# A change to a kernel

A Trainium2 kernel in Tile. Each change is traced through the code before it is run; then its result is given, and at the end why.

## The inputs

From the reference program:

~~~python
D_MODEL = 1024
BATCH = 1
SEQ = 512
DEPTH = 2
GRID_W = 64
CTX_LEN = 256
D_MIX = D_MODEL
CONV_W = D_MIX // 4
CONV_GROUPS = 4
CONV_K = 31
GLA_W = D_MIX // 4
GLA_HEADS = 4
GLA_DV = GLA_W // GLA_HEADS
GLA_DK = GLA_DV // 2
GLA_RANK = 16
GLA_GATE_NORM = 16.0
GLA_CHUNK = 64
ATT_W = D_MIX - CONV_W - GLA_W
HEAD_DIM = 64
N_HEADS = ATT_W // HEAD_DIM
N_KV_HEADS = 2
Q_BLOCK = 128
ROPE_BASE = 10000.0
ROT_FREQS = HEAD_DIM // 4
D_FF = 2816
N_MOD = 9
EPS = 1e-6
IN_SIZES = (CONV_W, CONV_W, GLA_HEADS * GLA_DK, GLA_HEADS * GLA_DK, GLA_W, GLA_W,
            GLA_RANK, GLA_RANK, ATT_W, N_KV_HEADS * HEAD_DIM, N_KV_HEADS * HEAD_DIM)
IN_WIDTH = sum(IN_SIZES)
kernel_name = "hymba_style_conv_gla_gqa_macaron_dit"
_drawn_inputs = setup_inputs
def setup_inputs(seed: int = 0) -> dict:
    key = jax.random.key(seed)
    ks = jax.random.split(key, 20)
    nrm = lambda k, shape, s: jax.random.normal(k, shape, jnp.float32) * s
    D = D_MODEL
    return {
        "x": nrm(ks[0], (BATCH, SEQ, D), 1.0),
        "c": nrm(ks[1], (BATCH, D), 1.0),
        "ctx": nrm(ks[2], (BATCH, CTX_LEN, D), 1.0),
        "c_ctx": nrm(ks[3], (D,), 1.0),
        "w_ada": nrm(ks[4], (DEPTH, D, N_MOD * D), 0.5 * D ** -0.5),
        "b_ada": nrm(ks[5], (DEPTH, N_MOD * D), 0.02),
        "g_norm": 1.0 + nrm(ks[6], (DEPTH, 3, D), 0.02),
        "w_ffn_in": nrm(ks[7], (DEPTH, 2, D, 2 * D_FF), D ** -0.5),
        "w_ffn_out": nrm(ks[8], (DEPTH, 2, D_FF, D), D_FF ** -0.5),
        "w_in": nrm(ks[9], (DEPTH, D, IN_WIDTH), D ** -0.5),
        "w_out": nrm(ks[10], (DEPTH, D_MIX, D), D_MIX ** -0.5),
        "w_dw": nrm(ks[11], (DEPTH, CONV_K, CONV_W), CONV_K ** -0.5),
        "b_dw": nrm(ks[12], (DEPTH, CONV_W), 0.02),
        "conv_norm_g": 1.0 + nrm(ks[13], (DEPTH, CONV_W), 0.02),
        "conv_norm_b": nrm(ks[14], (DEPTH, CONV_W), 0.02),
        "w_gla_gate": nrm(ks[15], (DEPTH, 2, GLA_RANK, GLA_HEADS * GLA_DK), GLA_RANK ** -0.5),
        "b_gla_gate": nrm(ks[16], (DEPTH, 2, GLA_HEADS * GLA_DK), 0.1),
        "gla_norm_g": 1.0 + nrm(ks[17], (DEPTH, GLA_HEADS, GLA_DV), 0.02),
        "q_norm_g": 1.0 + nrm(ks[18], (DEPTH, HEAD_DIM), 0.02),
        "k_norm_g": 1.0 + nrm(ks[19], (DEPTH, HEAD_DIM), 0.02),
    }
def setup_inputs(seed=0):
    import zlib
    import numpy as np
    out = dict(_drawn_inputs(seed))
    spreads = {}
    factors = {'ctx': 2.811,
     'g_norm': 6.318,
     'b_dw': 43.465,
     'conv_norm_g': 64.0,
     'conv_norm_b': 64.0,
     'b_gla_gate': 8.0,
     'gla_norm_g': 8.0,
     'q_norm_g': 8.0,
     'k_norm_g': 8.0}
    for name, (base, spread) in spreads.items():
        noise = np.random.default_rng([zlib.crc32(name.encode()), seed]).standard_normal(out[name].shape)
        drawn = base * np.exp(spread * noise) if base else spread * noise
        out[name] = __import__('jax').numpy.asarray(drawn.astype(out[name].dtype))
    for name, factor in factors.items():
        out[name] = (out[name] * factor).astype(out[name].dtype)
    return out
~~~

## The kernel

This version passes the check below. Parts that the changes do not touch are left out, as marked.

~~~python
import itertools
from contextlib import ExitStack
import concourse.bass as bass
import concourse.tile as tile
from concourse import mybir
from concourse._compat import with_exitstack
F32 = mybir.dt.float32
F32R = mybir.dt.float32r
I32 = mybir.dt.int32
AF = mybir.ActivationFunctionType
ALU = mybir.AluOpType
AX = mybir.AxisListType
PSUM = bass.MemoryType.PSUM
P = 128
D = 1024
KT = D // P
NX = 512
NCT = 256
T = NX + NCT
DEPTH = 2
FT = 22
N_MOD = 9
CONV_K = 31
EPS = 1e-6
TOKW = 416
O_BADA = 0
O_GN = 72
O_WDW = O_GN + 24
O_BDW = O_WDW + 62
O_CNG = O_BDW + 2
O_CNB = O_CNG + 2
O_GLG = O_CNB + 2
O_QN = O_GLG + 2
O_KN = O_QN + 1
O_WG = O_KN + 1
CSTW = O_WG + 256
G_ID = 0
G_CEN = 128
G_UF = 256
G_UB = 384
G_SF = 512
G_SB = 640
G_COS = 768
G_SIN = 1280
G_HM = 1792
G_SEL = 1796
G_ONE = 1798
GLBW = 1800
SEGX = (0, NX)
SEGC = (NX, NCT)
SLOTS = {"A": 8, "B": 6, "C": 4, "D": 2, "E": 5, "F": 3, "G": 4, "v": 1, "q": 2, "m": 2}
@with_exitstack
def backbone_kernel(ctx: ExitStack, tc: tile.TileContext, xT_d, cT_d, wada_d, w1_d, w2_d, wt_d, wk_d, wo_d,
                    cst_d, glb_d, out_d):
    nc = tc.nc
    const = ctx.enter_context(tc.tile_pool(name="const", bufs=1))
    wp = ctx.enter_context(tc.tile_pool(name="wp", bufs=1))
    hp = ctx.enter_context(tc.tile_pool(name="hp", bufs=8))
    sp = ctx.enter_context(tc.tile_pool(name="sp", bufs=1))
    sm = ctx.enter_context(tc.tile_pool(name="sm", bufs=4))
    big = ctx.enter_context(tc.tile_pool(name="big", bufs=2, space=PSUM))
    sml = ctx.enter_context(tc.tile_pool(name="sml", bufs=2, space=PSUM))
    park = ctx.enter_context(tc.tile_pool(name="park", bufs=1, space=bass.MemoryType.DRAM))
    glb = const.tile([P, GLBW], F32, name="glb")
    cst = [const.tile([P, CSTW], F32, name=f"cst{l}") for l in range(DEPTH)]
    mods = [const.tile([P, 2, N_MOD * KT], F32, name=f"mods{l}") for l in range(DEPTH)]
    gs = [const.tile([P, 2, 3 * KT], F32, name=f"gs{l}") for l in range(DEPTH)]
    spad = const.tile([P, KT, 32], F32, name="spad")
    cT = const.tile([P, KT, 2], F32, name="cT")
    ident = glb[:, G_ID:G_ID + P]
    ones = glb[:, G_ONE:G_ONE + 1]
    sel2 = glb[:, G_SEL:G_SEL + 2]
    uf = [glb[:, G_UF:G_UF + P], glb[:, G_UB:G_UB + P]]
    us = [glb[:, G_SF:G_SF + P], glb[:, G_SB:G_SB + P]]
    cen = glb[:, G_CEN:G_CEN + P]
    cos = glb[:, G_COS:G_COS + NX]
    sin = glb[:, G_SIN:G_SIN + NX]
    hm = glb[:, G_HM:G_HM + 4]
    def slot(tag, name, shape=(P, T), dt=F32):
        return sp.tile(list(shape), dt, tag=tag, name=name, bufs=SLOTS[tag])
    def bigt(name):
        return big.tile([P, 1024], F32, tag="big", name=name)
    def smlt(name, shape=(P, 512), tag="sml"):
        return sml.tile(list(shape), F32, tag=tag, name=name, bufs=2 if tag == "sml" else 1)
    def load_split(src, n=1024):
        r = wp.tile([P, 1024], F32, tag="raw", name="raw", bufs=2)
        nc.sync.dma_start(out=r[:, :n], in_=src)
        hi = wp.tile([P, 1024], F32R, tag="whi", name="whi", bufs=3)
        lo = wp.tile([P, 1024], F32R, tag="wlo", name="wlo", bufs=3)
        nc.scalar.copy(out=hi[:, :n], in_=r[:, :n])
        nc.vector.tensor_tensor(out=lo[:, :n], in0=r[:, :n], in1=hi[:, :n].bitcast(F32), op=ALU.subtract)
        return hi, lo
    def split(hi, lo, src):
        nc.scalar.copy(out=hi, in_=src)
        nc.vector.tensor_tensor(out=lo, in0=src, in1=hi.bitcast(F32), op=ALU.subtract)
    def rsqrt(v, n):
        y = sm.tile([P, 12], F32, tag="rsq_y", name="rsq_y")[:, :n]
        nv = sm.tile([P, 12], F32, tag="rsq_n", name="rsq_n")[:, :n]
        a = sm.tile([P, 12], F32, tag="rsq_a", name="rsq_a")[:, :n]
        nc.vector.tensor_scalar(out=y.bitcast(I32), in0=v.bitcast(I32), scalar1=1, scalar2=None,
                                op0=ALU.logical_shift_right)
        nc.vector.tensor_scalar(out=nv, in0=v, scalar1=-0.5, scalar2=None, op0=ALU.mult)
        nc.vector.tensor_scalar(out=y.bitcast(I32), in0=y.bitcast(I32), scalar1=-1.0,
                                scalar2=float(0x5F3759DF), op0=ALU.mult, op1=ALU.add)
        for _ in range(4):
            nc.vector.tensor_tensor(out=a, in0=y, in1=y, op=ALU.mult)
            nc.vector.tensor_tensor(out=a, in0=a, in1=nv, op=ALU.mult)
            nc.vector.scalar_tensor_tensor(out=y, in0=a, scalar=1.5, in1=y, op0=ALU.add, op1=ALU.mult)
        return y
    def ada(l, m0):
        ms = [m for m in (m0, m0 + 1) if m < N_MOD]
        nj = 2 * len(ms)
        ps = smlt("adaps", tag="ao")
        for k in range(KT):
            for j in range(nj):
                r = slot("G", "adaw", (P, 512))
                nc.sync.dma_start(out=r, in_=wada_d[l, ms[j // 2], k, :, (j % 2) * 512:(j % 2 + 1) * 512])
                nc.tensor.matmul(out=ps[32 * j:32 * j + 32, :], lhsT=spad[:, k, :], rhs=r, start=(k == 0),
                                 stop=(k == KT - 1))
            yield
        sb = slot("F", "adasb", (P, 512))
        nc.scalar.copy(out=sb[:32 * nj], in_=ps[:32 * nj])
        pt = smlt("adapt", (P, 4, P))
        for s in range(4):
            nc.tensor.transpose(out=pt[:, s, :32 * nj], in_=sb[:32 * nj, s * P:(s + 1) * P],
                                identity=ident[:32 * nj, :32 * nj])
        for v in range(2):
            dst = mods[l][:, v, m0 * KT:m0 * KT + 4 * nj]
            nc.vector.tensor_tensor(
                out=dst.rearrange("p (j s) -> p j s", s=4),
                in0=pt[:, :, v:32 * nj:32].rearrange("p s j -> p j s"),
                in1=cst[l][:, O_BADA + m0 * KT:O_BADA + m0 * KT + 4 * nj].rearrange("p (j s) -> p j s", s=4),
                op=ALU.add)
        for m in ms:
            for v in range(2):
                d = mods[l][:, v, m * KT:(m + 1) * KT]
                if m % 3 == 1:
                    nc.vector.scalar_tensor_tensor(
                        out=gs[l][:, v, (m // 3) * KT:(m // 3 + 1) * KT], in0=d, scalar=1.0,
                        in1=cst[l][:, O_GN + (m // 3) * KT:O_GN + (m // 3 + 1) * KT],
                        op0=ALU.add, op1=ALU.mult)
                elif m in (2, 8):
                    nc.vector.tensor_scalar(out=d, in0=d, scalar1=0.5, scalar2=None, op0=ALU.mult)
        yield
    def chain(*gens):
        for g in gens:
            yield from g
    def advance(gen, n=1):
        for _ in range(n):
            if next(gen, StopIteration) is StopIteration:
                return
    xt = [None] * KT
    class Norm:
        def __init__(self, l, j):
            self.l, self.j = l, j
            self.acc = slot("v", "acc")
            self.hh = self.hl = None
        def feed(self, seg, k):
            t0, n = seg
            if k == 0:
                nc.scalar.activation(out=self.acc[:, t0:t0 + n], in_=xt[k][:, t0:t0 + n], func=AF.Square)
                return
            s = slot("F", "sq")
            nc.scalar.activation(out=s[:, :n], in_=xt[k][:, t0:t0 + n], func=AF.Square)
            if k < KT - 1:
                nc.vector.tensor_tensor(out=self.acc[:, t0:t0 + n], in0=self.acc[:, t0:t0 + n], in1=s[:, :n],
                                        op=ALU.add)
            else:
                self.finish(seg, s)
        def finish(self, seg, s):
            l, j = self.l, self.j
            t0, n = seg
            v = 0 if t0 < NX else 1
            nt = n // P
            if self.hh is None:
                self.hh = [hp.tile([P, T], F32R, tag="hh", name=f"hh{k}") for k in range(KT)]
                self.hl = [hp.tile([P, T], F32R, tag="hl", name=f"hl{k}") for k in range(KT)]
            st = smlt("st")
            for t in range(nt):
                nc.tensor.matmul(out=st[:, t:t + 1], lhsT=self.acc[:, t0 + t * P:t0 + (t + 1) * P], rhs=ones,
                                 start=True, stop=False)
                nc.tensor.matmul(out=st[:, t:t + 1], lhsT=s[:, t * P:(t + 1) * P], rhs=ones,
                                 start=False, stop=True)
            var = sm.tile([P, 4], F32, tag="var", name="var")
            nc.vector.tensor_scalar(out=var[:, :nt], in0=st[:, :nt], scalar1=1.0 / D, scalar2=EPS,
                                    op0=ALU.mult, op1=ALU.add)
            r = rsqrt(var[:, :nt], nt)
            rb = smlt("rb")
            for t in range(nt):
                nc.tensor.transpose(out=rb[:, t * P:(t + 1) * P], in_=r[:, t:t + 1].to_broadcast([P, P]),
                                    identity=ident)
            for k in range(KT):
                a = slot("E", "nrm")
                nc.vector.tensor_tensor(out=a[:, :n], in0=xt[k][:, t0:t0 + n], in1=rb[:, :n], op=ALU.mult)
                nc.scalar.activation(out=a[:, :n], in_=a[:, :n], func=AF.Identity,
                                     scale=gs[l][:, v, j * KT + k:j * KT + k + 1],
                                     bias=mods[l][:, v, 3 * j * KT + k:3 * j * KT + k + 1])
                split(self.hh[k][:, t0:t0 + n], self.hl[k][:, t0:t0 + n], a[:, :n])
    def mm3(outs, w, m, segs, first, last):
        for o, (t0, n) in zip(outs, segs):
            nc.tensor.matmul(out=o, lhsT=w[0], rhs=m[0][:, t0:t0 + n], start=first, stop=False)
        for o, (t0, n) in zip(outs, segs):
            nc.tensor.matmul(out=o, lhsT=w[0], rhs=m[1][:, t0:t0 + n], start=False, stop=False)
        for o, (t0, n) in zip(outs, segs):
            nc.tensor.matmul(out=o, lhsT=w[1], rhs=m[0][:, t0:t0 + n], start=False, stop=last)
    def add_gated(l, mod, d, seg, o):
        t0, n = seg
        v = 0 if t0 < NX else 1
        x = xt[d][:, t0:t0 + n]
        nc.vector.scalar_tensor_tensor(out=x, in0=o[:, :n], scalar=mods[l][:, v, mod * KT + d:mod * KT + d + 1],
                                       in1=x, op0=ALU.mult, op1=ALU.add)
    def ffn(l, i, nm, segs, fill, per_up, first_up, after, ends):
        j = 2 * i
        hh, hl = nm.hh, nm.hl
        nt = sum(n for _, n in segs)
        def up(f):
            ps = []
            for t in (f, FT + f):
                whi, wlo = load_split(w1_d[l, i, t])
                p = bigt("up")
                ps.append(p)
                for k in range(KT):
                    ks = slice(k * P, (k + 1) * P)
                    mm3([p[:, t0:t0 + n] for t0, n in segs], (whi[:, ks], wlo[:, ks]), (hh[k], hl[k]), segs,
                        k == 0, k == KT - 1)
            a = slot("E", "sil")
            nc.scalar.activation(out=a[:, :nt], in_=ps[0][:, :nt], func=AF.Silu)
            nc.vector.tensor_tensor(out=a[:, :nt], in0=a[:, :nt], in1=ps[1][:, :nt], op=ALU.mult)
            gh = slot("B", "gh", dt=F32R)
            gl = slot("C", "gl", dt=F32R)
            split(gh[:, :nt], gl[:, :nt], a[:, :nt])
            return gh, gl
        def down_seg(w, g, d, seg):
            t0, n = seg
            o = smlt("dn", tag=("sml" if t0 == 0 else "pj"))
            ds = slice(d * P, (d + 1) * P)
            for q in range(len(w)):
                mm3([o[:, :n]], (w[q][0][:, ds], w[q][1][:, ds]), g[q], [seg], q == 0, q == len(w) - 1)
            add_gated(l, 3 * j + 2, d, seg, o)
        def down(c, g, tail):
            w = [load_split(w2_d[l, i, 2 * c + q]) for q in range(2)]
            if not tail:
                for d in range(KT):
                    for seg in segs:
                        down_seg(w, g, d, seg)
            else:
                for seg in ends:
                    for d in range(KT):
                        down_seg(w, g, d, seg)
                        after(seg, d)
        prev = None
        for c in range(FT // 2):
            g = []
            for q in range(2):
                g.append(up(2 * c + q))
                advance(fill, first_up if c == 0 else per_up)
            if prev is not None:
                down(c - 1, prev, False)
            prev = g
        down(FT // 2 - 1, prev, True)
    PJ = ("pj", "ao")
    SWAP = [(i + 16) % 32 for i in range(32)]
    def col(l, o):
        return cst[l][:, o:o + 1]
    def mix(l, nm, last, new_norm, ends):
        hh, hl = nm.hh, nm.hl
        own = [SEGX] if last else [SEGX, SEGC]
        both = [SEGX, SEGC]
        no = sum(n for _, n in own)
        nto = no // P
        def proj(m, segs, evac, step=KT, tags=PJ):
            whi, wlo = load_split(wt_d[l, m])
            for seg in segs:
                p = smlt("pj", tag=tags[next(flip) % len(tags)])
                for k in range(KT):
                    ks = slice(k * P, (k + 1) * P)
                    mm3([p[:, :seg[1]]], (whi[:, ks], wlo[:, ks]), (hh[k], hl[k]), [seg], k == 0, k == KT - 1)
                    if (k + 1) % step == 0 and k < KT - 1:
                        yield
                evac(p[:, :seg[1]], slice(seg[0], seg[0] + seg[1]))
                yield
        flip = itertools.count()
        def run(gen):
            for _ in gen:
                pass
        def stats(src, nt, st):
            st = st[:, :16].rearrange("p (t h) -> p t h", h=2)
            for t in range(nt):
                nc.tensor.matmul(out=st[:, t, :], lhsT=src[:, t * P:(t + 1) * P], rhs=sel2, start=True, stop=True)
            return st
        def inv_rms(st, nt):
            var = sm.tile([P, 12], F32, tag="var12", name="var12")
            nc.vector.tensor_scalar(out=var[:, :2 * nt], in0=st[:, :nt, :].rearrange("p t h -> p (t h)"),
                                    scalar1=1.0 / 64, scalar2=EPS, op0=ALU.mult, op1=ALU.add)
            return rsqrt(var[:, :2 * nt], 2 * nt)
        def spread(r, nt):
            rb = bigt("spread")
            w = slot("F", "rexp", (P, 12, 64))
            nc.scalar.copy(out=w[:, :2 * nt, :], in_=r.unsqueeze(2).to_broadcast([P, 2 * nt, 64]))
            wv = w.rearrange("p a b -> p (a b)")
            for t in range(nt):
                nc.tensor.transpose(out=rb[:, t * P:(t + 1) * P], in_=wv[:, t * P:(t + 1) * P], identity=ident)
            return rb
        pk = park.tile([P, KT, T], F32, name=f"park{l}", tag=f"park{l}")
# ... lines 305 to 308 left out
        gT = slot("C", "gT", (64, T))
        nc.gpsimd.memset(gT[32:64, :], 1.0)
        tb = [bigt("tok") for _ in range(2)]
        tp = [tb[t // 2][:, 512 * (t % 2):512 * (t % 2) + TOKW] for t in range(4)]
# ... lines 313 to 323 left out
        for t in range(6):
# ... lines 325 to 327 left out
            gk = sm.tile([P, 32], F32, tag="gk", name="gk")
# ... lines 329 to 332 left out
        def vtok(t):
            return vt[t // 3][:, t % 3, :]
# ... lines 335 to 343 left out
        def conv_in(c):
            sg = slot("E", "sg")
            cv.append(slot("E", "cacc"))
            def ev_gate(p, s, sg=sg):
                nc.scalar.activation(out=sg[:, s], in_=p, func=AF.Sigmoid)
            def ev_val(p, s, sg=sg, c=c):
                dst = hx[c][:, 15:15 + NX] if s.start == 0 else hc[:, c, 15:15 + NCT]
                nc.vector.tensor_tensor(out=dst, in0=sg[:, s], in1=p, op=ALU.mult)
            run(proj(2 + 2 + c, own, ev_gate))
            run(proj(2 + c, own, ev_val))
        conv_in(0)
        kT = slot("C", "kT")
        run(proj(1, both, lambda p, s: nc.scalar.copy(out=kT[:, s], in_=p)))
        qT = slot("C", "qT")
        run(proj(0, own, lambda p, s: nc.scalar.activation(out=qT[:, s], in_=p, func=AF.Copy, scale=32 ** -0.5)))
        conv_in(1)
        hi_pri = tc.high_priority(offset=1000)
        hi_pri.__enter__()
        la = [slot("B", f"la{i}", (P, 3, 256)) for i in range(2)]
# ... lines 363 to 373 left out
        def lat(t, d):
            return la[t // 3][:, t % 3, d * P:(d + 1) * P]
        kend = [slot("B", f"kend{i}", (P, 3, 2, P)) for i in range(2)]
        for i in range(2):
# ... lines 378 to 390 left out
        for d in range(2):
# ... lines 392 to 396 left out
            dc = sm.tile([P, 12], F32, tag=f"dec{d}", name=f"dec{d}", bufs=1)
# ... lines 398 to 430 left out
        oT = [slot("D", f"oT{a}") for a in range(2)]
# ... lines 432 to 462 left out
        def rope(x, sh):
            nc.vector.stream_shuffle(out=sh[:, :NX], in_=x[:, :NX], mask=SWAP)
            nc.gpsimd.tensor_tensor(out=sh[:, :NX], in0=sh[:, :NX], in1=sin, op=ALU.mult)
            nc.gpsimd.tensor_tensor(out=x[:, :NX], in0=x[:, :NX], in1=cos, op=ALU.mult)
            nc.vector.tensor_tensor(out=x[:, :NX], in0=x[:, :NX], in1=sh[:, :NX], op=ALU.add)
        def pjt(name):
            return smlt(name, tag=PJ[next(flip) % 2])
        kx = slot("G", "kx")
        tmp = slot("G", "ktmp")
        def ev_k(p, s):
            nc.scalar.activation(out=kx[:, s], in_=p, func=AF.Copy, scale=col(l, O_KN))
            nc.scalar.activation(out=tmp[:, s], in_=p, func=AF.Square)
        run(proj(8, both, ev_k))
        r = inv_rms(stats(tmp, 6, pjt("kst")), 6)
        w = slot("G", "kexp", (P, 12, 64))
        nc.scalar.copy(out=w, in_=r.unsqueeze(2).to_broadcast([P, 12, 64]))
        wv = w.rearrange("p a b -> p (a b)")
        for t0, n in both:
            rb = pjt("krb")
            for t in range(n // P):
                nc.tensor.transpose(out=rb[:, t * P:(t + 1) * P], in_=wv[:, t0 + t * P:t0 + (t + 1) * P],
                                    identity=ident)
            nc.vector.tensor_tensor(out=kx[:, t0:t0 + n], in0=kx[:, t0:t0 + n], in1=rb[:, :n], op=ALU.mult)
        rope(kx, tmp)
        kh = slot("G", "kh", dt=F32R)
        kl = slot("G", "kl", dt=F32R)
        split(kh, kl, kx)
        K2 = []
        for e in range(2):
            pr = []
            for s in (kh, kl):
                t_ = slot("C", "kdup", dt=F32R)
                for g in range(2):
                    nc.gpsimd.dma_start(out=t_[64 * g:64 * g + 64, :], in_=s[64 * e:64 * e + 64, :])
                pr.append(t_)
            K2.append(pr)
        Q2, NRQ = {}, {}
        def queries(m):
            x = slot("G", "qx")
            tmp = slot("G", "qtmp")
            def ev_q(p, s):
                nc.scalar.activation(out=x[:, s], in_=p, func=AF.Copy, scale=col(l, O_QN))
                nc.scalar.activation(out=tmp[:, s], in_=p, func=AF.Square)
            run(proj(9 + m, own, ev_q))
            y = inv_rms(stats(tmp, nto, pjt("qst")), nto)
            r = sm.tile([P, 12], F32, tag=f"rq{m}", name=f"rq{m}", bufs=1)
            nc.vector.tensor_scalar(out=r[:, :2 * nto], in0=y, scalar1=-0.125, scalar2=None, op0=ALU.mult)
            NRQ[m] = r
            rope(x, tmp)
            qh = slot("G", "qh", dt=F32R)
            ql = slot("G", "ql", dt=F32R)
            split(qh[:, :no], ql[:, :no], x[:, :no])
            pr = []
            for e in range(2):
                t_ = slot("B", "qst2", dt=F32R)
                nc.gpsimd.dma_start(out=t_[0:64, :no], in_=qh[64 * e:64 * e + 64, :no])
                nc.gpsimd.dma_start(out=t_[64:128, :no], in_=ql[64 * e:64 * e + 64, :no])
                pr.append(t_)
            Q2[m] = pr
# ... lines 522 to 536 left out
        for a in range(2):
            s_ = slot("E", "sr")
            run(proj(6 + a, own, lambda p, s, s_=s_: nc.scalar.activation(out=s_[:, s], in_=p, func=AF.Silu)))
            sr.append(s_)
        mh = [hp.tile([P, T], F32R, tag="hh", name=f"mh{k}") for k in range(KT)]
        ml = [hp.tile([P, T], F32R, tag="hl", name=f"ml{k}") for k in range(KT)]
        for c in range(2):
            acc = cv[c]
            cp = bigt("cp")
            for t0, n in own:
# ... lines 547 to 564 left out
        pes, pts, sums, aos = {}, {}, {}, {}
        def keys(t):
            ks = both if t < 4 else [SEGC]
            return ks, ks[0][0], sum(n for _, n in ks)
        def scores(m, t, e):
            ks, k0, nk = keys(t)
            if (t, e) == (0, 0):
                sums[m] = sm.tile([P, 12], F32, tag="sums", name="sums", bufs=2)
                aos[m] = slot("D", "ao")
# ... lines 574 to 581 left out
            mn = sm.tile([P, 1], F32, tag="mn", name="mn")
# ... lines 583 to 643 left out
        def out_seg(w, d, seg):
            t0, n = seg
            o = smlt("op", tag=("sml" if t0 == 0 else "pj"))
            for k in range(KT):
                ks = slice(k * P, (k + 1) * P)
                mm3([o[:, :n]], (w[0][:, ks], w[1][:, ks]), (mh[k], ml[k]), [seg], k == 0, k == KT - 1)
            add_gated(l, 5, d, seg, o)
            nx.feed(seg, d)
# ... lines 652 to 657 left out
        for seg in ends:
            for i in range(hold):
                out_seg(ws[i], KT - hold + i, seg)
        return nx
    nc.sync.dma_start(out=cT, in_=cT_d)
    nc.vector.memset(spad, 0.0)
    nc.scalar.activation(out=spad[:, :, 0:2], in_=cT, func=AF.Silu)
    nc.sync.dma_start(out=glb, in_=glb_d)
    for l in range(DEPTH):
        nc.sync.dma_start(out=cst[l], in_=cst_d[l])
    first = ada(0, 0)
    advance(first, 4)
    for k in range(KT):
        xt[k] = slot("A", f"xt{k}")
        nc.sync.dma_start(out=xt[k], in_=xT_d[:, k, :])
    advance(first, 100)
    nm = Norm(0, 0)
    for seg in [SEGX, SEGC]:
        for k in range(KT):
            nm.feed(seg, k)
    HALF = [(0, 256), (256, 256)]
    for l in range(DEPTH):
        last = l == DEPTH - 1
        both = [SEGX, SEGC]
        nxt = Norm(l, 1)
        fill = chain(*[ada(0, m) for m in (2, 4, 6, 8)]) if l == 0 else iter(())
        ffn(l, 0, nm, both, fill, 2, 5, nxt.feed, both)
        advance(fill, 100)
        nm = mix(l, nxt, last, lambda: Norm(l, 2), HALF if last else both)
        if not last:
            nxt = Norm(l + 1, 0)
            fill = chain(*[ada(1, m) for m in (0, 2, 4, 6, 8)])
            ffn(l, 1, nm, both, fill, 2, 2, nxt.feed, both)
            advance(fill, 100)
            nm = nxt
        else:
            def store(seg, d):
                t0, n = seg
                nc.sync.dma_start(out=out_d[:, d, t0:t0 + n], in_=xt[d][:, t0:t0 + n])
            ffn(l, 1, nm, [SEGX], iter(()), 0, 0, store, [SEGX])
def _layout(inputs):
# ... lines 699 to 710 left out
    cols = np.concatenate(
        [ar(512, 768), ar(0, 512), ar(1024, 1280), ar(1824, 1952)]
        + [np.concatenate([1312 + 64 * m + ar(64), 1312 + 64 * (4 + m) + ar(64)]) for m in range(4)])
    wt = g["w_in"][:, :, cols]
    nm = len(cols) // P
    r["wt"] = f(wt.reshape(DEPTH, KT, P, nm, P).transpose(0, 3, 2, 1, 4).reshape(DEPTH, nm, P, D))
    cols = np.concatenate([ar(768, 1024), ar(1952, 2080), ar(1280, 1312)])
# ... lines 718 to 723 left out
    cst = np.zeros((DEPTH, P, CSTW), np.float32)
    for l in range(DEPTH):
# ... lines 726 to 731 left out
        c[:, O_QN] = np.tile(g["q_norm_g"][l], 2)
        c[:, O_KN] = np.tile(g["k_norm_g"][l], 2)
# ... lines 734 to 744 left out
    half = (i[:, None] // 64) == (i[None, :] // 64)
# ... lines 746 to 761 left out
def kernel(**inputs):
# ... lines 763 to 767 left out
    for name, a in _layout(inputs).items():
        arrays[f"in_{name}_dram"] = a
        args.append(nc.dram_tensor(f"in_{name}_dram", a.shape, mybir.dt.from_np(a.dtype), kind="ExternalInput").ap())
    args.append(nc.dram_tensor("out_0_dram", (P, KT, NX), F32, kind="ExternalOutput").ap())
# ... lines 772 to 777 left out
~~~

## The check

Each version is built for the chip and then run in the instruction-level simulator with its race detector on. The run must end, and the outputs must be finite and agree with the reference within bounds. A version can fail by a data race, a semaphore race, a deadlock, NaN or inf, wrong values, a read of memory that it has not written, or a refusal by the build. The simulator fills memory that was never written with NaN and refuses most reads of bytes that still belong to an earlier tile. Tile gives a tile its slot at its first write; tiles of one tag take their slots in the order in which the code first writes them, while other ready work may be reordered; a deadlock over slots is found when the kernel is built. The race detector takes semaphore waits and drains, with what follows from them, as order. Queue order serves between TensorE's matmuls and transposes, except in the row-tile case below; on another engine it does not order a compute instruction's write after an earlier compute instruction's read, whatever the distance. It also counts as data races, when nothing orders them, two engines on one PSUM bank and 32-partition quadrant, reads included; two matmuls from different row tiles of one tiling mode into one bank and quadrant; and two Pool instructions in which different Q7 cores both read or both write the same 16 partitions, the cores being counted from each operand's start partition. A wait on an engine's compute instruction covers its earlier compute instructions. Most reads of SBUF or PSUM bytes last written under another tensor's name are refused, padding included.

## Change 1, to the kernel above

~~~diff
--- before.py
+++ after.py
@@ -48,14 +48,14 @@
 GLBW = 1800
 SEGX = (0, NX)
 SEGC = (NX, NCT)
-SLOTS = {"A": 8, "B": 6, "C": 4, "D": 2, "E": 5, "F": 3, "G": 4, "v": 1, "q": 2, "m": 2}
+HW = T + 2
+SLOTS = {"a": 4, "b": 4, "c": 2, "d": 6, "A": 8, "E": 5, "F": 3, "v": 1, "q": 2, "m": 2}
 @with_exitstack
 def backbone_kernel(ctx: ExitStack, tc: tile.TileContext, xT_d, cT_d, wada_d, w1_d, w2_d, wt_d, wk_d, wo_d,
                     cst_d, glb_d, out_d):
     nc = tc.nc
     const = ctx.enter_context(tc.tile_pool(name="const", bufs=1))
     wp = ctx.enter_context(tc.tile_pool(name="wp", bufs=1))
-    hp = ctx.enter_context(tc.tile_pool(name="hp", bufs=8))
     sp = ctx.enter_context(tc.tile_pool(name="sp", bufs=1))
     sm = ctx.enter_context(tc.tile_pool(name="sm", bufs=4))
     big = ctx.enter_context(tc.tile_pool(name="big", bufs=2, space=PSUM))
@@ -65,8 +65,8 @@
     cst = [const.tile([P, CSTW], F32, name=f"cst{l}") for l in range(DEPTH)]
     mods = [const.tile([P, 2, N_MOD * KT], F32, name=f"mods{l}") for l in range(DEPTH)]
     gs = [const.tile([P, 2, 3 * KT], F32, name=f"gs{l}") for l in range(DEPTH)]
-    spad = const.tile([P, KT, 32], F32, name="spad")
-    cT = const.tile([P, KT, 2], F32, name="cT")
+    sc = const.tile([P, KT, 2], F32, name="sc")
+    one32 = const.tile([P, 32], F32, name="one32")
     ident = glb[:, G_ID:G_ID + P]
     ones = glb[:, G_ONE:G_ONE + 1]
     sel2 = glb[:, G_SEL:G_SEL + 2]
@@ -77,7 +77,11 @@
     sin = glb[:, G_SIN:G_SIN + NX]
     hm = glb[:, G_HM:G_HM + 4]
     def slot(tag, name, shape=(P, T), dt=F32):
-        return sp.tile(list(shape), dt, tag=tag, name=name, bufs=SLOTS[tag])
+        return sp.tile(list(shape), dt, tag=tag, name=name, bufs=SLOTS[tag[0]])
+    def htiles(g, name, n=T):
+        hh = [slot(("aaaacddd"[k]) + g, f"{name}h{k}", (P, n), F32R) for k in range(KT)]
+        hl = [slot(("bbbbcddd"[k]) + g, f"{name}l{k}", (P, n), F32R) for k in range(KT)]
+        return hh, hl
     def bigt(name):
         return big.tile([P, 1024], F32, tag="big", name=name)
     def smlt(name, shape=(P, 512), tag="sml"):
@@ -102,46 +106,79 @@
         nc.vector.tensor_scalar(out=nv, in0=v, scalar1=-0.5, scalar2=None, op0=ALU.mult)
         nc.vector.tensor_scalar(out=y.bitcast(I32), in0=y.bitcast(I32), scalar1=-1.0,
                                 scalar2=float(0x5F3759DF), op0=ALU.mult, op1=ALU.add)
-        for _ in range(4):
+        for _ in range(3):
             nc.vector.tensor_tensor(out=a, in0=y, in1=y, op=ALU.mult)
             nc.vector.tensor_tensor(out=a, in0=a, in1=nv, op=ALU.mult)
             nc.vector.scalar_tensor_tensor(out=y, in0=a, scalar=1.5, in1=y, op0=ALU.add, op1=ALU.mult)
         return y
-    def ada(l, m0):
-        ms = [m for m in (m0, m0 + 1) if m < N_MOD]
-        nj = 2 * len(ms)
-        ps = smlt("adaps", tag="ao")
-        for k in range(KT):
-            for j in range(nj):
-                r = slot("G", "adaw", (P, 512))
-                nc.sync.dma_start(out=r, in_=wada_d[l, ms[j // 2], k, :, (j % 2) * 512:(j % 2 + 1) * 512])
-                nc.tensor.matmul(out=ps[32 * j:32 * j + 32, :], lhsT=spad[:, k, :], rhs=r, start=(k == 0),
-                                 stop=(k == KT - 1))
-            yield
+    def ada_out(l, m, nv, ps, nr, r0):
         sb = slot("F", "adasb", (P, 512))
-        nc.scalar.copy(out=sb[:32 * nj], in_=ps[:32 * nj])
+        nc.scalar.copy(out=sb[:nr], in_=ps[:nr])
         pt = smlt("adapt", (P, 4, P))
         for s in range(4):
-            nc.tensor.transpose(out=pt[:, s, :32 * nj], in_=sb[:32 * nj, s * P:(s + 1) * P],
-                                identity=ident[:32 * nj, :32 * nj])
-        for v in range(2):
-            dst = mods[l][:, v, m0 * KT:m0 * KT + 4 * nj]
+            nc.tensor.transpose(out=pt[:, s, :nr], in_=sb[:nr, s * P:(s + 1) * P], identity=ident[:nr, :nr])
+        for v in range(nv):
+            d = mods[l][:, v, m * KT:(m + 1) * KT]
+            c0, st = r0(v)
             nc.vector.tensor_tensor(
-                out=dst.rearrange("p (j s) -> p j s", s=4),
-                in0=pt[:, :, v:32 * nj:32].rearrange("p s j -> p j s"),
-                in1=cst[l][:, O_BADA + m0 * KT:O_BADA + m0 * KT + 4 * nj].rearrange("p (j s) -> p j s", s=4),
+                out=d.rearrange("p (j s) -> p j s", s=4),
+                in0=pt[:, :, c0:c0 + st + 1:st].rearrange("p s j -> p j s"),
+                in1=cst[l][:, O_BADA + m * KT:O_BADA + (m + 1) * KT].rearrange("p (j s) -> p j s", s=4),
                 op=ALU.add)
-        for m in ms:
-            for v in range(2):
-                d = mods[l][:, v, m * KT:(m + 1) * KT]
-                if m % 3 == 1:
-                    nc.vector.scalar_tensor_tensor(
-                        out=gs[l][:, v, (m // 3) * KT:(m // 3 + 1) * KT], in0=d, scalar=1.0,
-                        in1=cst[l][:, O_GN + (m // 3) * KT:O_GN + (m // 3 + 1) * KT],
-                        op0=ALU.add, op1=ALU.mult)
-                elif m in (2, 8):
-                    nc.vector.tensor_scalar(out=d, in0=d, scalar1=0.5, scalar2=None, op0=ALU.mult)
+            if m % 3 == 1:
+                nc.vector.scalar_tensor_tensor(
+                    out=gs[l][:, v, (m // 3) * KT:(m // 3 + 1) * KT], in0=d, scalar=1.0,
+                    in1=cst[l][:, O_GN + (m // 3) * KT:O_GN + (m // 3 + 1) * KT], op0=ALU.add, op1=ALU.mult)
+            elif m in (2, 8):
+                nc.vector.tensor_scalar(out=d, in0=d, scalar1=0.5, scalar2=None, op0=ALU.mult)
+    def ada(l, m, tags):
+        nv = 1 if l == DEPTH - 1 and m >= 5 else 2
+        ps = None
+        accs = []
+        for half in range(2):
+            acc = [slot("qm"[v], "adacc", (P, 512)) for v in range(nv)]
+            for k in range(KT):
+                r = slot(tags, "adaw", (P, 512))
+                nc.sync.dma_start(out=r, in_=wada_d[l, m, k, :, half * 512:(half + 1) * 512])
+                for v in range(nv):
+                    if k == 0:
+                        nc.vector.tensor_scalar(out=acc[v], in0=r, scalar1=sc[:, k, v:v + 1], scalar2=None,
+                                                op0=ALU.mult)
+                    else:
+                        nc.vector.scalar_tensor_tensor(out=acc[v], in0=r, scalar=sc[:, k, v:v + 1], in1=acc[v],
+                                                       op0=ALU.mult, op1=ALU.add)
+                if k < KT - 1:
+                    yield
+            accs.append(acc)
+            yield
+        ps = smlt("adaps", tag="ao")
+        for half in range(2):
+            for v in range(nv):
+                j = nv * half + v
+                nc.tensor.matmul(out=ps[32 * j:32 * j + 32, :], lhsT=one32, rhs=accs[half][v], start=True, stop=True)
+        ada_out(l, m, nv, ps, 64 * nv, lambda v: (32 * v, 32 * nv))
         yield
+    def ada_first(l):
+        cT = slot("c2", "cT", (P, KT, 2))
+        nc.sync.dma_start(out=cT, in_=cT_d)
+        nc.sync.dma_start(out=cst[l], in_=cst_d[l])
+        nc.sync.dma_start(out=glb[:, :P], in_=glb_d[:, :P])
+        nc.sync.dma_start(out=glb[:, G_ONE:], in_=glb_d[:, G_ONE:])
+        spad = slot("c2", "spad", (P, KT, 32))
+        nc.vector.memset(spad, 0.0)
+        nc.scalar.activation(out=sc, in_=cT, func=AF.Silu)
+        nc.vector.tensor_copy(out=spad[:, :, 0:2], in_=sc)
+        ps = [smlt("adaps", tag=g) for g in ("ao", "pj")]
+        tags = itertools.cycle(["a2"] * 4 + ["b2"] * 4 + ["d2"] * 6 + ["E"] * 5 + ["a1"] * 0)
+        for m in (1, 0):
+            for k in range(KT):
+                for half in range(2):
+                    r = slot(next(tags), "adaw", (P, 512))
+                    nc.sync.dma_start(out=r, in_=wada_d[l, m, k, :, half * 512:(half + 1) * 512])
+                    nc.tensor.matmul(out=ps[m][32 * half:32 * half + 32, :], lhsT=spad[:, k, :], rhs=r,
+                                     start=(k == 0), stop=(k == KT - 1))
+            ada_out(l, m, 2, ps[m], 64, lambda v: (v, 32))
+            yield
     def chain(*gens):
         for g in gens:
             yield from g
@@ -150,12 +187,10 @@
             if next(gen, StopIteration) is StopIteration:
                 return
     xt = [None] * KT
-    class Norm:
-        def __init__(self, l, j):
-            self.l, self.j = l, j
+    class Stats:
+        def __init__(self):
             self.acc = slot("v", "acc")
-            self.hh = self.hl = None
-        def feed(self, seg, k):
+        def square(self, seg, k):
             t0, n = seg
             if k == 0:
                 nc.scalar.activation(out=self.acc[:, t0:t0 + n], in_=xt[k][:, t0:t0 + n], func=AF.Square)
@@ -166,15 +201,11 @@
                 nc.vector.tensor_tensor(out=self.acc[:, t0:t0 + n], in0=self.acc[:, t0:t0 + n], in1=s[:, :n],
                                         op=ALU.add)
             else:
-                self.finish(seg, s)
-        def finish(self, seg, s):
-            l, j = self.l, self.j
+                self.last = s
+        def spread(self, seg):
             t0, n = seg
-            v = 0 if t0 < NX else 1
+            s = self.last
             nt = n // P
-            if self.hh is None:
-                self.hh = [hp.tile([P, T], F32R, tag="hh", name=f"hh{k}") for k in range(KT)]
-                self.hl = [hp.tile([P, T], F32R, tag="hl", name=f"hl{k}") for k in range(KT)]
             st = smlt("st")
             for t in range(nt):
                 nc.tensor.matmul(out=st[:, t:t + 1], lhsT=self.acc[:, t0 + t * P:t0 + (t + 1) * P], rhs=ones,
@@ -189,13 +220,57 @@
             for t in range(nt):
                 nc.tensor.transpose(out=rb[:, t * P:(t + 1) * P], in_=r[:, t:t + 1].to_broadcast([P, P]),
                                     identity=ident)
+            return rb
+    class Norm(Stats):
+        def __init__(self, l, j, g):
+            super().__init__()
+            self.l, self.j, self.g = l, j, g
+            self.hh = None
+        def feed(self, seg, k):
+            self.square(seg, k)
+            if k < KT - 1:
+                return
+            l, j = self.l, self.j
+            t0, n = seg
+            v = 0 if t0 < NX else 1
+            if self.hh is None:
+                self.hh, self.hl = htiles(self.g, "n")
+            rb = self.spread(seg)
             for k in range(KT):
                 a = slot("E", "nrm")
-                nc.vector.tensor_tensor(out=a[:, :n], in0=xt[k][:, t0:t0 + n], in1=rb[:, :n], op=ALU.mult)
-                nc.scalar.activation(out=a[:, :n], in_=a[:, :n], func=AF.Identity,
-                                     scale=gs[l][:, v, j * KT + k:j * KT + k + 1],
-                                     bias=mods[l][:, v, 3 * j * KT + k:3 * j * KT + k + 1])
-                split(self.hh[k][:, t0:t0 + n], self.hl[k][:, t0:t0 + n], a[:, :n])
+                hi, lo = self.hh[k][:, t0:t0 + n], self.hl[k][:, t0:t0 + n]
+                shift = mods[l][:, v, 3 * j * KT + k:3 * j * KT + k + 1]
+                nc.vector.scalar_tensor_tensor(out=a[:, :n], in0=xt[k][:, t0:t0 + n],
+                                               scalar=gs[l][:, v, j * KT + k:j * KT + k + 1], in1=rb[:, :n],
+                                               op0=ALU.mult, op1=ALU.mult)
+                nc.scalar.activation(out=hi, in_=a[:, :n], func=AF.Identity, bias=shift)
+                nc.vector.scalar_tensor_tensor(out=lo, in0=a[:, :n], scalar=shift, in1=hi.bitcast(F32), op0=ALU.add,
+                                               op1=ALU.subtract)
+    class Scale(Stats):
+        def __init__(self, l, j, g, nseg=2):
+            super().__init__()
+            self.l, self.j = l, j
+            o = "21"[int(g) - 1]
+            self.hh, self.hl = htiles(g, "s", HW)
+            self.rb = slot("c" + o, "rb", (P, HW))
+            nc.vector.memset(self.rb[:, NX:NX + 2], 1.0)
+        def shifts(self):
+            for k in range(KT):
+                split(self.hh[k][:, NX:NX + 2], self.hl[k][:, NX:NX + 2],
+                      mods[self.l][:, :, 3 * self.j * KT + k])
+        def feed(self, seg, k):
+            l, j = self.l, self.j
+            t0, n = seg
+            v, c0 = (0, 0) if t0 < NX else (1, 2)
+            x, g = xt[k][:, t0:t0 + n], gs[l][:, v, j * KT + k:j * KT + k + 1]
+            hi, lo = self.hh[k][:, t0 + c0:t0 + c0 + n], self.hl[k][:, t0 + c0:t0 + c0 + n]
+            nc.scalar.activation(out=hi, in_=x, func=AF.Copy, scale=g)
+            nc.vector.scalar_tensor_tensor(out=lo, in0=x, scalar=g, in1=hi.bitcast(F32), op0=ALU.mult,
+                                           op1=ALU.subtract)
+            self.square(seg, k)
+            if k == KT - 1:
+                rb = self.spread(seg)
+                nc.scalar.copy(out=self.rb[:, t0 + c0:t0 + c0 + n], in_=rb[:, :n])
     def mm3(outs, w, m, segs, first, last):
         for o, (t0, n) in zip(outs, segs):
             nc.tensor.matmul(out=o, lhsT=w[0], rhs=m[0][:, t0:t0 + n], start=first, stop=False)
@@ -209,33 +284,44 @@
         x = xt[d][:, t0:t0 + n]
         nc.vector.scalar_tensor_tensor(out=x, in0=o[:, :n], scalar=mods[l][:, v, mod * KT + d:mod * KT + d + 1],
                                        in1=x, op0=ALU.mult, op1=ALU.add)
-    def ffn(l, i, nm, segs, fill, per_up, first_up, after, ends):
+    def ffn(l, i, nm, segs, g, fill, per_up, first_up, after, ends):
         j = 2 * i
-        hh, hl = nm.hh, nm.hl
-        nt = sum(n for _, n in segs)
+        hh, hl, rb = nm.hh, nm.hl, nm.rb
+        o = "21"[int(g) - 1]
+        nt = sum(n for _, n in segs) + 2
+        cols, p0 = ([(0, 386), (386, 384)], 126) if len(segs) == 2 else ([(0, 256), (256, 258)], 256)
         def up(f):
-            ps = []
+            uv = []
             for t in (f, FT + f):
                 whi, wlo = load_split(w1_d[l, i, t])
                 p = bigt("up")
-                ps.append(p)
                 for k in range(KT):
                     ks = slice(k * P, (k + 1) * P)
-                    mm3([p[:, t0:t0 + n] for t0, n in segs], (whi[:, ks], wlo[:, ks]), (hh[k], hl[k]), segs,
-                        k == 0, k == KT - 1)
-            a = slot("E", "sil")
-            nc.scalar.activation(out=a[:, :nt], in_=ps[0][:, :nt], func=AF.Silu)
-            nc.vector.tensor_tensor(out=a[:, :nt], in0=a[:, :nt], in1=ps[1][:, :nt], op=ALU.mult)
-            gh = slot("B", "gh", dt=F32R)
-            gl = slot("C", "gl", dt=F32R)
-            split(gh[:, :nt], gl[:, :nt], a[:, :nt])
+                    mm3([p[:, p0 + t0:p0 + t0 + n] for t0, n in cols], (whi[:, ks], wlo[:, ks]), (hh[k], hl[k]),
+                        cols, k == 0, k == KT - 1)
+                a = slot("E", "upv", (P, HW))
+                nc.vector.tensor_tensor(out=a[:, :nt], in0=p[:, p0:p0 + nt], in1=rb[:, :nt], op=ALU.mult)
+                if t == f:
+                    for v, (t0, n) in enumerate(segs):
+                        c = slice(t0 + 2 * v, t0 + 2 * v + n)
+                        nc.scalar.activation(out=a[:, c], in_=a[:, c], func=AF.Silu, bias=a[:, NX + v:NX + v + 1])
+                uv.append(a)
+            sil, u = uv
+            for v, (t0, n) in enumerate(segs):
+                c = slice(t0 + 2 * v, t0 + 2 * v + n)
+                nc.vector.scalar_tensor_tensor(out=sil[:, c], in0=u[:, c], scalar=u[:, NX + v:NX + v + 1],
+                                               in1=sil[:, c], op0=ALU.add, op1=ALU.mult)
+            gh = slot("a" + o, "gh", (P, HW), F32R)
+            gl = slot("b" + o, "gl", (P, HW), F32R)
+            split(gh[:, :nt], gl[:, :nt], sil[:, :nt])
             return gh, gl
         def down_seg(w, g, d, seg):
             t0, n = seg
             o = smlt("dn", tag=("sml" if t0 == 0 else "pj"))
             ds = slice(d * P, (d + 1) * P)
             for q in range(len(w)):
-                mm3([o[:, :n]], (w[q][0][:, ds], w[q][1][:, ds]), g[q], [seg], q == 0, q == len(w) - 1)
+                mm3([o[:, :n]], (w[q][0][:, ds], w[q][1][:, ds]), g[q], [(t0 if t0 < NX else t0 + 2, n)], q == 0,
+                    q == len(w) - 1)
             add_gated(l, 3 * j + 2, d, seg, o)
         def down(c, g, tail):
             w = [load_split(w2_d[l, i, 2 * c + q]) for q in range(2)]
@@ -262,8 +348,10 @@
     SWAP = [(i + 16) % 32 for i in range(32)]
     def col(l, o):
         return cst[l][:, o:o + 1]
-    def mix(l, nm, last, new_norm, ends):
+    def mix(l, nm, last, gr, new_norm, ends):
         hh, hl = nm.hh, nm.hl
+        o_ = "21"[int(gr) - 1]
+        gB, gC, gG, gD = "d" + o_, "a" + o_, "b" + o_, "c" + o_
         own = [SEGX] if last else [SEGX, SEGC]
         both = [SEGX, SEGC]
         no = sum(n for _, n in own)
@@ -306,7 +394,7 @@
             nc.sync.dma_start(out=pk[:, k, :no], in_=xt[k][:, :no])
         vt = [slot("A", f"vt{i}", (P, 3, 256)) for i in range(2)]
         av = slot("v", "av", (P, 6, P))
-        gT = slot("C", "gT", (64, T))
+        gT = slot(gC, "gT", (64, T))
         nc.gpsimd.memset(gT[32:64, :], 1.0)
         tb = [bigt("tok") for _ in range(2)]
         tp = [tb[t // 2][:, 512 * (t % 2):512 * (t % 2) + TOKW] for t in range(4)]
@@ -352,14 +440,14 @@
             run(proj(2 + 2 + c, own, ev_gate))
             run(proj(2 + c, own, ev_val))
         conv_in(0)
-        kT = slot("C", "kT")
+        kT = slot(gC, "kT")
         run(proj(1, both, lambda p, s: nc.scalar.copy(out=kT[:, s], in_=p)))
-        qT = slot("C", "qT")
+        qT = slot(gC, "qT")
         run(proj(0, own, lambda p, s: nc.scalar.activation(out=qT[:, s], in_=p, func=AF.Copy, scale=32 ** -0.5)))
         conv_in(1)
         hi_pri = tc.high_priority(offset=1000)
         hi_pri.__enter__()
-        la = [slot("B", f"la{i}", (P, 3, 256)) for i in range(2)]
+        la = [slot(gB, f"la{i}", (P, 3, 256)) for i in range(2)]
         for i in range(2):
             z = bigt("z")
             for t in range(3):
@@ -373,7 +461,7 @@
             nc.vector.scalar_tensor_tensor(out=lv, in0=z[:, :T], scalar=0.0, in1=u, op0=ALU.min, op1=ALU.subtract)
         def lat(t, d):
             return la[t // 3][:, t % 3, d * P:(d + 1) * P]
-        kend = [slot("B", f"kend{i}", (P, 3, 2, P)) for i in range(2)]
+        kend = [slot(gB, f"kend{i}", (P, 3, 2, P)) for i in range(2)]
         for i in range(2):
             ep = bigt("ep")
             for t in range(3):
@@ -428,7 +516,7 @@
         attm = [slot("m", f"attm{d}", (P, 4, P)) for d in range(2)]
         for d in range(2):
             nc.gpsimd.memset(attm[d], 0.0)
-        oT = [slot("D", f"oT{a}") for a in range(2)]
+        oT = [slot(gD, f"oT{a}") for a in range(2)]
         for t in range(nto):
             ap_ = bigt("ap").rearrange("p (d h i) -> p d h i", d=2, h=4)
             qb = []
@@ -467,14 +555,14 @@
             nc.vector.tensor_tensor(out=x[:, :NX], in0=x[:, :NX], in1=sh[:, :NX], op=ALU.add)
         def pjt(name):
             return smlt(name, tag=PJ[next(flip) % 2])
-        kx = slot("G", "kx")
-        tmp = slot("G", "ktmp")
+        kx = slot(gG, "kx")
+        tmp = slot(gG, "ktmp")
         def ev_k(p, s):
             nc.scalar.activation(out=kx[:, s], in_=p, func=AF.Copy, scale=col(l, O_KN))
             nc.scalar.activation(out=tmp[:, s], in_=p, func=AF.Square)
         run(proj(8, both, ev_k))
         r = inv_rms(stats(tmp, 6, pjt("kst")), 6)
-        w = slot("G", "kexp", (P, 12, 64))
+        w = slot(gG, "kexp", (P, 12, 64))
         nc.scalar.copy(out=w, in_=r.unsqueeze(2).to_broadcast([P, 12, 64]))
         wv = w.rearrange("p a b -> p (a b)")
         for t0, n in both:
@@ -484,22 +572,22 @@
                                     identity=ident)
             nc.vector.tensor_tensor(out=kx[:, t0:t0 + n], in0=kx[:, t0:t0 + n], in1=rb[:, :n], op=ALU.mult)
         rope(kx, tmp)
-        kh = slot("G", "kh", dt=F32R)
-        kl = slot("G", "kl", dt=F32R)
+        kh = slot(gG, "kh", dt=F32R)
+        kl = slot(gG, "kl", dt=F32R)
         split(kh, kl, kx)
         K2 = []
         for e in range(2):
             pr = []
             for s in (kh, kl):
-                t_ = slot("C", "kdup", dt=F32R)
+                t_ = slot(gC, "kdup", dt=F32R)
                 for g in range(2):
                     nc.gpsimd.dma_start(out=t_[64 * g:64 * g + 64, :], in_=s[64 * e:64 * e + 64, :])
                 pr.append(t_)
             K2.append(pr)
         Q2, NRQ = {}, {}
         def queries(m):
-            x = slot("G", "qx")
-            tmp = slot("G", "qtmp")
+            x = slot(gG, "qx")
+            tmp = slot(gG, "qtmp")
             def ev_q(p, s):
                 nc.scalar.activation(out=x[:, s], in_=p, func=AF.Copy, scale=col(l, O_QN))
                 nc.scalar.activation(out=tmp[:, s], in_=p, func=AF.Square)
@@ -509,12 +597,12 @@
             nc.vector.tensor_scalar(out=r[:, :2 * nto], in0=y, scalar1=-0.125, scalar2=None, op0=ALU.mult)
             NRQ[m] = r
             rope(x, tmp)
-            qh = slot("G", "qh", dt=F32R)
-            ql = slot("G", "ql", dt=F32R)
+            qh = slot(gG, "qh", dt=F32R)
+            ql = slot(gG, "ql", dt=F32R)
             split(qh[:, :no], ql[:, :no], x[:, :no])
             pr = []
             for e in range(2):
-                t_ = slot("B", "qst2", dt=F32R)
+                t_ = slot(gB, "qst2", dt=F32R)
                 nc.gpsimd.dma_start(out=t_[0:64, :no], in_=qh[64 * e:64 * e + 64, :no])
                 nc.gpsimd.dma_start(out=t_[64:128, :no], in_=ql[64 * e:64 * e + 64, :no])
                 pr.append(t_)
@@ -538,8 +626,7 @@
             s_ = slot("E", "sr")
             run(proj(6 + a, own, lambda p, s, s_=s_: nc.scalar.activation(out=s_[:, s], in_=p, func=AF.Silu)))
             sr.append(s_)
-        mh = [hp.tile([P, T], F32R, tag="hh", name=f"mh{k}") for k in range(KT)]
-        ml = [hp.tile([P, T], F32R, tag="hl", name=f"ml{k}") for k in range(KT)]
+        mh, ml = htiles(gr, "m")
         for c in range(2):
             acc = cv[c]
             cp = bigt("cp")
@@ -570,7 +657,7 @@
             ks, k0, nk = keys(t)
             if (t, e) == (0, 0):
                 sums[m] = sm.tile([P, 12], F32, tag="sums", name="sums", bufs=2)
-                aos[m] = slot("D", "ao")
+                aos[m] = slot(gD, "ao")
             s = bigt("s")
             lhs = Q2[m][e][:, t * P:(t + 1) * P]
             for i in range(2):
@@ -659,42 +746,51 @@
             for i in range(hold):
                 out_seg(ws[i], KT - hold + i, seg)
         return nx
-    nc.sync.dma_start(out=cT, in_=cT_d)
-    nc.vector.memset(spad, 0.0)
-    nc.scalar.activation(out=spad[:, :, 0:2], in_=cT, func=AF.Silu)
-    nc.sync.dma_start(out=glb, in_=glb_d)
-    for l in range(DEPTH):
-        nc.sync.dma_start(out=cst[l], in_=cst_d[l])
-    first = ada(0, 0)
-    advance(first, 4)
+    nc.vector.memset(one32, 1.0)
+    first = ada_first(0)
+    next(first)
     for k in range(KT):
         xt[k] = slot("A", f"xt{k}")
         nc.sync.dma_start(out=xt[k], in_=xT_d[:, k, :])
-    advance(first, 100)
-    nm = Norm(0, 0)
+    nm = Scale(0, 0, "1")
     for seg in [SEGX, SEGC]:
         for k in range(KT):
             nm.feed(seg, k)
-    HALF = [(0, 256), (256, 256)]
+    next(first)
+    nm.shifts()
+    nc.sync.dma_start(out=glb[:, P:G_ONE], in_=glb_d[:, P:G_ONE])
+    nc.sync.dma_start(out=cst[1], in_=cst_d[1])
+    def shifted(s):
+        s.shifts()
+        return s
+    both = [SEGX, SEGC]
+    half = [(0, 256), (256, 256)]
+    g = "1"
     for l in range(DEPTH):
         last = l == DEPTH - 1
-        both = [SEGX, SEGC]
-        nxt = Norm(l, 1)
-        fill = chain(*[ada(0, m) for m in (2, 4, 6, 8)]) if l == 0 else iter(())
-        ffn(l, 0, nm, both, fill, 2, 5, nxt.feed, both)
-        advance(fill, 100)
-        nm = mix(l, nxt, last, lambda: Norm(l, 2), HALF if last else both)
+        o = "21"[int(g) - 1]
+        nxt = Norm(l, 1, g)
+        todo = range(2, N_MOD) if l == 0 else (5, 6, 7, 8)
+        fill = chain(*[ada(l, m, "d" + o) for m in todo])
+        ffn(l, 0, nm, both, g, fill, 5 if l == 0 else 3, 9 if l == 0 else 3, nxt.feed, both)
+        advance(fill, 1000)
+        nm = mix(l, nxt, last, g, lambda: shifted(Scale(l, 2, o)), half if last else both)
+        g, o = o, g
         if not last:
-            nxt = Norm(l + 1, 0)
-            fill = chain(*[ada(1, m) for m in (0, 2, 4, 6, 8)])
-            ffn(l, 1, nm, both, fill, 2, 2, nxt.feed, both)
-            advance(fill, 100)
-            nm = nxt
+            fill = chain(*[ada(1, m, "d" + o) for m in range(5)])
+            lazy = []
+            def after(seg, d):
+                if not lazy:
+                    advance(fill, 1000)
+                    lazy.append(shifted(Scale(l + 1, 0, g)))
+                lazy[0].feed(seg, d)
+            ffn(l, 1, nm, both, g, fill, 4, 4, after, both)
+            nm = lazy[0]
         else:
             def store(seg, d):
                 t0, n = seg
                 nc.sync.dma_start(out=out_d[:, d, t0:t0 + n], in_=xt[d][:, t0:t0 + n])
-            ffn(l, 1, nm, [SEGX], iter(()), 0, 0, store, [SEGX])
+            ffn(l, 1, nm, [SEGX], g, iter(()), 0, 0, store, [SEGX])
 def _layout(inputs):
     import numpy as np
     f = np.ascontiguousarray
~~~

### Trace

1. The diff, hunk by hunk.
   - `SLOTS`: tags B, C, D, G and pool `hp` go. Two families `a,b,c,d` + "1"/"2" come, with 4, 4, 2 and 6 slots; `HW` = 770.
   - `const`: `spad` and `cT` leave; `sc` and `one32` come.
   - `htiles`: hi and lo tiles spread over a, b, c, d.
   - `rsqrt`: three rounds instead of four.
   - `ada`: VectorE accumulates into `q`/`m` slots, then `one32` matmuls into the `ao` bank. `ada_out` writes `mods` and `gs` for `range(nv)`.
   - `ada_first`: PE path for m = 1, 0, with loads in a2, b2, d2, E.
   - `Norm` is rewritten. The new `Scale` holds scaled x plus two shift columns at 512 and 513, and an `rb` row tile in family c.
   - `ffn`: 770 or 514 columns at a PSUM offset, scaled by `rb`, with bias columns.
   - `mix`: tags renamed. The driver is reordered, and `glb` is loaded in parts.

2. Space. Full-size slots before: 16 in `hp` plus 8+6+4+2+5+3+4+1 = 33, total 49. After: 32 in the two families plus 8+5+3+1 = 17, total 49. The 37 slots in a, b, c, d and E grow by 8 bytes each, 296 bytes before padding. `const` loses 1024+64 and gains 64+128. `adacc` is 2048 bytes, the size of `attm`; the q tile's own line is left out. Growth is small, so it likely still fits; no sum is taken.

3. PSUM in `up`. Two segments: `p0` = 126, so (0,386) lands on 126..511 and (386,384) on 512..895. One segment: `p0` = 256, so (0,256) lands on 256..511 and (256,258) on 512..769. Each matmul stays inside one 512-word bank. Does a `start` clear another open group? The two pieces lie in different banks. Closed.

4. `ada` indices. `j = nv * half + v` puts row blocks at 0, 32, 64, 96 for nv = 2. `c0:c0+st+1:st` for v = 1 is 32:97:64, columns 32 and 96, which are halves 0 and 1 of v = 1. For nv = 1, rows 0 and 32 are written, `nr` = 64, and the slice is 0:33:32. In `ada_first` the slice for v = 1 is 1:34:32, columns 1 and 33. All match. Every 32-row block has its own `start=True`; the Trainium skill's PSUM page states that clearing is per bank and quadrant, so blocks do not disturb each other. All use the full 128 rows, so no different row tiles meet.

5. Timing of `ada`. Each generator yields 8 + 8 + 1 = 17 times. Layer 0: the first two ups advance 18, so m = 2 is complete before `down(0)` reads it. The other 20 ups add 100, giving 118 of 119; `advance(fill, 1000)` ends m = 8 before `mix`. Layer 1's m = 0..4 need 85, and 22 × 4 = 88. m = 5..8 need 68; 66 come inside `ffn` and the rest before `mix`. The order holds.

6. Initial loads. `glb[:, :P]` and `glb[:, G_ONE:]` arrive before `ident` and `ones` are used. The remainder, including `sel2`, arrives before layer 0's `ffn` and `mix`. `cst[1]` is loaded before `ada(1, ...)`. `cT` and `spad` fill c2; `cT` is released after `sc` is written, and `rb` takes its slot. Closed.

7. Could slots form a cycle? In layer 0's `mix`, gr = "1": `mh[4]` and `ml[4]` fill c1, and the new `Scale(0,2,"2")` wants its `rb` in c1. That memset must await the last read of `mh[4]` or `ml[4]`. If the first segment's `feed` ends early, its PSUM `rb` stays in an `sml` bank until the copy. The second segment starts at 512, or at 256 in the last layer, so `out_seg` takes tag `pj`, not `sml`. Its matmuls finish, c1 frees, and the memset and copy follow. The later vector `add_gated` work is ready and need not stand behind the memset. The `new_norm()` call itself is in a left-out line.

8. Other tags. In `mix`, a, b, c, d of the other family replace C, G, D, B with the same counts 4, 4, 2, 6. `ffn` puts `gh`/`gl` in the other family's a/b, `adaw` in its d, and `rb` in its c. `lazy` creates `Scale(1,0,"2")` after all ups, when the old `hh` is no longer read; c1 has two slots for the old and new `rb`. Family letters alternate to g = "2" in layer 1 and "1" in its second `ffn`. No cycle is seen.

9. Who writes the shift columns? `shifts` runs `split(self.hh[k][:, NX:NX + 2], ..., mods[self.l][:, :, 3 * self.j * KT + k])`, reading both v = 0 and v = 1. For (l, j) = (0,0), m = 0 comes from `ada_first` with `ada_out(l, m, 2, ...)`. For (0,2), m = 6 comes with nv = 2. For (1,0), m = 0 has nv = 2. These three are complete.

10. The fourth is (1,2). `mix(l, nxt, last, g, lambda: shifted(Scale(l, 2, o)), ...)` takes the same lambda in the last layer, so `shifts` reads `mods[1][:, 0:2, 48 + k]`, which is m = 6. Its writer is `ada(1, 6, ...)`, where `nv = 1 if l == DEPTH - 1 and m >= 5 else 2` gives nv = 1. `ada_out` then loops `for v in range(nv)`, v = 0 alone. Does anything else write `mods[1][:, 1, 48:56]`? The m < 5 calls end at column 39, and `mods` has no memset in the printed code; the old code wrote both v for every m. `mods1` is a `const` tile with its own bytes, so these bytes have never been written.

11. Consequence: `nc.scalar.copy(out=hi, in_=src)` reads the NaN fill in its second column for k = 0, and the subtract reads it again. Does it stay unread afterwards? With one segment, `cols` reaches column 513, so the up matmuls stream it, and `a[:, :nt]` and `split(gh[:, :nt], ...)` carry it. `Silu` uses only bias column 512, and `down_seg` reads 0..511. The output itself would stay finite, since NaN keeps to column 513. The unwritten read is nonetheless real and happens on every schedule.

12. Numerics elsewhere. The gain applied before the matmul and `rb` after it is algebraically the norm, with the shift as an added column and `rb` = 1 there. The second factor `(u + shift) * sil` matches. Three Newton rounds from the magic constant suffice for fp32.

13. Weighing. Slots, banks and indices close. One fault is certain: layer 1's last `Scale.shifts` reads eight words per partition that no instruction wrote. The first event is that read. The forecast is a failure by a read of never-written memory.

Verdict before the run: it reads memory that it has not written, or goes out of bounds (chance of passing: 7 in 100).

### Result

The version read memory that it had not written, or went out of bounds.

~~~text
RuntimeError: Attempt to read data for sbuf tensor mods1_79 (id: 10) accessed memory that's partially uninitialized
~~~

## Trying a fix

Steps 9 and 10 found it. `mods1_79` in the message is the `const` tile `mods1`, and "partially uninitialized" fits the two-word read in `shifts`, whose second word belongs to v = 1 of m = 6. A repair must supply those eight padding words; a memset keeps the change's shorter `nv` path.

~~~diff
--- before.py
+++ after.py
@@ -748,4 +748,5 @@
         return nx
     nc.vector.memset(one32, 1.0)
+    nc.vector.memset(mods[DEPTH - 1][:, 1, 6 * KT:7 * KT], 0.0)
     first = ada_first(0)
     next(first)
~~~

The memset covers columns 48 to 55 of v = 1, and no `ada` call writes them later. Column 513 then carries finite zeros through the last `ffn`, whose bias is column 512 and whose outputs come from columns 0 to 511. No tile or slot is added. The other v = 1 values omitted in layer 1 are read only for a context segment, which does not occur there. The remaining risk is a late mismatch or race that the stopped run hid. Chance of passing: 88 in 100.

The patched version passed the check.

The run confirms that writing columns 48 to 55 of v = 1 removes the refused read and that no later fault was hidden (the patched version was not run on a chip). The patch only quiets the check: the bytes are now written before they are read, but the outputs do not depend on their value. The words also need not be supplied, as the try says they must be: the last layer could leave v = 1 out of `shifts` and fill column 513 from v = 0, which was not tried. It gives up no part of the change, at the price of one `memset`. Computing both v for m = 6 in `ada` is another place.

## Why change 1 failed

The deciding rule is the check's: most reads of bytes that nothing has written are refused, this copy's among them, even where the result is discarded later. Before the change, `ada` wrote both v for every m, so a slice over the whole v axis was always covered. By the code, a chip would carry stale bytes in the discarded column 513 without harming the output, so only the checker objects (chip not run).

The trace in hindsight. The forecast was right, and step 10 decided it. Step 11 rightly kept the bad column at 513. Recounted: 17 yields per `ada`; 119, 85 and 68 in total; 49 slots before and after; eight words per partition. Steps 7 and 8 rested partly on left-out `mix` lines, step 7 on where `new_norm` is called and on a guess about later vector work. Step 12 asserted that three rounds suffice. The patched version shares all of this apart from the memset, and its pass settles those doubts for the check.

To carry over. When a change stops computing part of a table because the last layer does not need it, list every read of that table in that layer, including slices that take the whole axis for columns later discarded.
